# A change to a kernel

A Trainium2 kernel in Tile. Each change is traced through the code before it is run; then its result is given, and at the end why.

## The inputs

From the reference program:

~~~python
D_MODEL = 2048
BATCH = 1
SEQ = 256
DEPTH = 1
MEM_LEN = 256
RMS_EPS = 1e-6
MLSTM_HEADS = 4
MLSTM_WIDTH = D_MODEL // 2
MLSTM_V_DIM = MLSTM_WIDTH // MLSTM_HEADS
MLSTM_QK_DIM = MLSTM_V_DIM // 2
MLSTM_QK_WIDTH = MLSTM_HEADS * MLSTM_QK_DIM
MLSTM_CHUNK = 64
GATE_SOFTCAP = 15.0
RWKV_WIDTH = D_MODEL // 2
RWKV_HEAD = 64
RWKV_HEADS = RWKV_WIDTH // RWKV_HEAD
RWKV_DECAY_RANK = 64
RWKV_A_RANK = 64
RWKV_GATE_RANK = 160
RWKV_GN_EPS = 64e-5
MLSTM_COLS = (MLSTM_QK_WIDTH, MLSTM_QK_WIDTH, MLSTM_WIDTH, MLSTM_WIDTH, MLSTM_HEADS, MLSTM_HEADS)
RWKV_COLS = (RWKV_WIDTH, RWKV_WIDTH, RWKV_WIDTH, RWKV_DECAY_RANK, RWKV_A_RANK, RWKV_GATE_RANK)
MLSTM_TOTAL = sum(MLSTM_COLS)
RWKV_TOTAL = sum(RWKV_COLS)
GATE_TOTAL = 2 * D_MODEL
IN_COLS = MLSTM_TOTAL + RWKV_TOTAL + GATE_TOTAL
XATTN_HEADS = 4
XATTN_HEAD_DIM = 128
XATTN_WIDTH = XATTN_HEADS * XATTN_HEAD_DIM
D_FF = 4 * D_MODEL
CONV_WIDTH = 3
kernel_name = "hybrid_mlstm_rwkv7_gated_xattn_convffn"
~~~

The reference program's inputs, by name, type and shape:

~~~text
x: float32 [1, 256, 2048]
mem: float32 [1, 256, 2048]
mix_pre_norm: float32 [1, 2048]
w_in: float32 [1, 2048, 10536]
mlstm_b_i: float32 [1, 4]
mlstm_b_f: float32 [1, 4]
mlstm_head_norm: float32 [1, 1024]
rwkv_mu: float32 [1, 3360]
rwkv_w0: float32 [1, 1024]
rwkv_w_up: float32 [1, 64, 1024]
rwkv_a0: float32 [1, 1024]
rwkv_a_up: float32 [1, 64, 1024]
rwkv_g_up: float32 [1, 160, 1024]
rwkv_k_k: float32 [1, 1024]
rwkv_k_a: float32 [1, 1024]
rwkv_r_k: float32 [1, 16, 64]
rwkv_ln_g: float32 [1, 1024]
rwkv_ln_b: float32 [1, 1024]
w_branch_a: float32 [1, 1024, 2048]
w_branch_b: float32 [1, 1024, 2048]
w_mix_out: float32 [1, 2048, 2048]
mix_post_norm: float32 [1, 2048]
xattn_pre_norm: float32 [1, 2048]
mem_norm: float32 [1, 2048]
xattn_wq: float32 [1, 2048, 512]
xattn_wkv: float32 [1, 2048, 1024]
xattn_wo: float32 [1, 512, 2048]
xattn_post_norm: float32 [1, 2048]
ffn_pre_norm: float32 [1, 2048]
ffn_w_up: float32 [1, 2048, 16384]
ffn_conv_w: float32 [1, 3, 16384]
ffn_conv_b: float32 [1, 16384]
ffn_w_down: float32 [1, 8192, 2048]
ffn_post_norm: float32 [1, 2048]
~~~

## The kernel

This version passes the check below. Parts that the changes do not touch are left out, as marked.

~~~python
import math
from contextlib import ExitStack
import numpy as np
import concourse.bass as bass
import concourse.tile as tile
from concourse import mybir
F32 = mybir.dt.float32
F32R = mybir.dt.float32r
AF = mybir.ActivationFunctionType
ALU = mybir.AluOpType
AX = mybir.AxisListType
P = 128
D = 2048
S = 256
KD = D // P
EPS = 1e-6
# ... lines 17 to 19 left out
DFF = 8192
# ... lines 21 to 38 left out
class Meter:
    def __init__(self, eng, fixed, per):
        self.eng, self.fixed, self.per, self.spent = eng, fixed, per, 0.0
# ... lines 42 to 52 left out
class Spread:
    RATE_D, RATE_A, CAP = 600.0, 820.0, 1200.0
    def __init__(self, act, dve):
        self.act, self.dve = act, dve
        self.bulk, self.back, self.chains = [], [], []
        self.cd = self.ca = 0.0
        self.tick = 0
    def _piece(self, s):
# ... lines 61 to 63 left out
        except StopIteration:
            s["done"] = True
        self.cd -= self.dve.spent - d0
        self.ca -= self.act.spent - a0
        if s["done"]:
# ... lines 69 to 71 left out
    def add(self, gen, chain=0, phase=0, back=False, ahead_of=None):
        s = {"gen": gen, "done": False, "gap": chain, "next": self.tick + phase}
        if ahead_of in self.back:
            self.back.insert(self.back.index(ahead_of), s)
        else:
            (self.chains if chain else self.back if back else self.bulk).append(s)
        return s
    def half(self):
        self.tick += 1
        self.cd = min(self.cd + self.RATE_D, self.CAP)
        self.ca = min(self.ca + self.RATE_A, self.CAP)
        for s in self.bulk[:1] + self.back[:2]:
            if self.cd > 0 and self.ca > 0 and not s["done"]:
                had = self.cd, self.ca
                self._piece(s)
                if (self.cd, self.ca) != had:
                    break
        for s in list(self.chains):
            if self.tick >= s["next"] and self.cd > -700 and self.ca > -700:
                self._piece(s)
                s["next"] = self.tick + s["gap"]
# ... lines 93 to 95 left out
    def patience(self, s, n):
        for _ in range(n):
            if s["done"]:
                break
            yield
        self.need(s)
    def need(self, s):
        while s and not s["done"]:
            if s in self.bulk:
                self._piece(self.bulk[0])
            elif s in self.back:
                self._piece(self.back[0])
            else:
                self._piece(s)
# ... lines 110 to 113 left out
def _layer(ctx, tc, nc, d, dbg):
    act, dve = Meter(nc.scalar, 200.0, 0.83), Meter(nc.vector, 70.0, 1.04)
    pool, pe, sp = nc.gpsimd, nc.tensor, nc.sync
    side = Spread(act, dve)
    cp = ctx.enter_context(tc.tile_pool(name="cp", bufs=1))
    wp = ctx.enter_context(tc.tile_pool(name="wp", bufs=4))
    mp = ctx.enter_context(tc.tile_pool(name="mp", bufs=1))
    pp = ctx.enter_context(tc.tile_pool(name="pp", bufs=4, space=bass.MemoryType.PSUM))
    def U(name, shape=None, dt=F32):
        return mp.tile(shape or [P, 8, S], dt, tag="U", bufs=7, name=name)
    def T2(name, shape=None, dt=F32):
        return mp.tile(shape or [P, 2, S], dt, tag="T2", bufs=6, name=name)
    def big(name, shape=None, dt=F32):
        return mp.tile(shape or [P, KD, S], dt, tag="big", bufs=2, name=name)
    def hT(name):
        return mp.tile([P, KD, S], F32R, tag="hT", bufs=2, name=name)
    def C(name, tag, shape=None, dt=F32):
        return mp.tile(shape or [P, S], dt, tag=tag, bufs=1, name=name)
    def small(name, shape, bufs=2):
        return mp.tile(shape, F32, tag="sm_" + name, bufs=bufs, name=name)
    def acc(name, shape=None):
        return pp.tile(shape or [P, 512], F32, tag="acc", bufs=4, name=name)
    def aux(name, shape=None):
        return pp.tile(shape or [P, 512], F32, tag="aux", bufs=4, name=name)
    def mm(out, lhsT, rhs, start=True, stop=True):
        pe.matmul(out, lhsT, rhs, start=start, stop=stop, skip_group_check=True)
    def keep_warm(n):
        q = aux("warm", [P, P])
        for _ in range(n):
            mm(q, ones.broadcast_to((P, P)), ones.broadcast_to((P, P)))
    x0 = [U("x0"), U("x1")]
    xq = [x0[c // 4][:, c % 4 * 2:c % 4 * 2 + 2] for c in range(8)]
    par = cp.tile([P, NPAR], F32, name="par")
    act.dma_start(par[:, 0:16], d["par"][:, 0:16])
    act.dma_start(par[:, 16:NPAR], d["par"][:, 16:NPAR])
    con = cp.tile([P, NCON], F32, name="con")
    up = C("up", "bg0", [P, 1024])
    def pcol(n, i=0, w=1):
        return par[:, PC[n] + i:PC[n] + i + w]
    def ccol(n, w, o=0):
        return con[:, CC[n] + o:CC[n] + o + w]
    ident = ccol("id", 128)
# ... lines 156 to 161 stand in the diff
    bones = cp.tile([P, P], F32R, name="bones")
    bf = C("bf", "ysb0", [P, P])
    pool.memset(bf, 0.0)
    for e in range(2):
        pool.memset(bf[E2[e], e * 64:e * 64 + 64], 1.0)
    pool.tensor_copy(bones, bf)
    seg = C("seg", "m1")
    pool.memset(seg, 1.0)
    pool.memset(seg[:, 0:S:64], 0.0)
    om = cp.tile([P, 27], F32, name="om")
    oka = cp.tile([P, 8], F32, name="oka")
    def rstd_of(out, ss, n, eps=EPS):
        v = small("var", [P, 8])[:, 0:out.shape[1]]
        dve.tensor_scalar(v, ss, 1.0 / n, eps, op0=ALU.mult, op1=ALU.add)
        pool.tensor_tensor(out, v, mhalf[:, 0:out.shape[1]], op=ALU.pow)
    def tables(name):
        nc.scalar.preload_act_table_set(name)
        act.spent += 1280.0
    def split(hi, lo, src):
        act.copy(hi, src)
        dve.tensor_sub(lo, src, hi)
    def split_gain(hi, lo, src, g):
        act.activation(hi, src, AF.Identity, scale=g)
        dve.scalar_tensor_tensor(lo, src, g, hi, op0=ALU.mult, op1=ALU.subtract)
    def bc(ap, n):
        return ap.unsqueeze(1).broadcast_to((ap.shape[0], n, ap.shape[1]))
    class Stat:
        def __init__(self, name, tag="ysb1", sq="au"):
            self.name, self.tag, self.sq = name, tag, sq
            self.rc = cp.tile([P, 2], F32, name=name + "_c")
            self.n = 0
            self.done = False
        def start(self):
# ... lines 195 to 223 stand in the diff
            q = aux("stb", [P, S])
            for t in range(2):
                mm(q[:, t * P:(t + 1) * P], self.rc[:, t:t + 1].broadcast_to((P, P)), ident)
            return q
        def column_of_sums(self, n=1):
            self.fold()
            for _ in range(n):
                yield
            self.column()
            self.done = False
            for _ in range(n):
                yield
            self.done = True
        def finish(self, n=2):
            yield from self.column_of_sums(n)
            self.rb = cp.tile([P, S], F32, tag="strb", bufs=1, name=self.name + "_b")
            dve.tensor_copy(self.rb, self.row())
            yield
    blocks = []
    def block(kind, srcs, xs, evac, before=None, cols=512, pool_=None, pre=None, bankwise=False, tail=0):
        blocks.append(dict(kind=kind, srcs=srcs, xs=xs, evac=evac, before=before, cols=cols,
# ... lines 245 to 253 stand in the diff
            while self.nd <= min(upto, len(self.src) - 1):
                s = self.src[self.nd]
                if self.nd < 8:
                    r = self.sm[self.nd // 4][:, self.nd % 4]
                else:
                    r = wp.tile(list(s.shape), F32, tag="raw", bufs=3, name="raw")
                sp.dma_start(r, s)
                self.raw[self.nd] = r
                self.nd += 1
        def staged(self, name, r, i):
            k, c = r.shape[1:]
            up = i - len(self.src) + 384
            o = 0
            if self.kind[i] == "fm":
                o = 16 if i % (16 if up >= 0 else 4) else 24
            w = wp.tile([P, 1024 + 128], F32R, tag=name, bufs=4, name=name)
            return w[:, o:o + k * c].rearrange("p (k c) -> p k c", k=k)
        def hi(self, upto):
            while self.ns <= min(upto, len(self.src) - 1):
                self.dma(self.ns)
                r = self.raw[self.ns]
                wh = self.staged("wh", r, self.ns)
                nc.scalar.copy(wh, r)
                self.st[self.ns] = [wh, None]
                self.ns += 1
        def first(self):
            r, wh, wl = self.raw.pop(0), self.staged("wh", self.src[0], 0), self.staged("wl", self.src[0], 0)
            nc.vector.tensor_copy(wh[:, 0], r[:, 0])
            for kj in range(2):
                x_split(0, kj)
                if kj:
                    nc.scalar.copy(wh[:, 1], r[:, 1])
                nc.vector.tensor_sub(wl[:, kj], r[:, kj], wh[:, kj])
            self.st[0] = [wh, wl]
            self.ns = self.nl = 1
        def lo(self, upto):
            self.hi(upto)
            while self.nl <= min(upto, len(self.src) - 1):
                r = self.raw.pop(self.nl)
                wl = self.staged("wl", r, self.nl)
                nc.vector.tensor_sub(wl, r, self.st[self.nl][0])
                self.st[self.nl][1] = wl
                self.nl += 1
    def tm_products(o, t, c, wx, first, last):
        wh, wl, xh, xl = wx
        t = slice(t // P * P, t // P * P + P)
        c = slice(c, c + 512)
# ... lines 301 to 329 stand in the diff
                side.half()
                side.more = lambda: feed.hi(i + 2)
                ahead = b["xs"](k)
                feed.lo(i + 3)
                feed.dma(i + 6)
                wh, wl = feed.st.pop(i)
                for kj in range(s.shape[1]):
# ... lines 337 to 350 stand in the diff
                                        first, last)
                            if len(banks) == 4 and g == 1:
                                side.half()
                    k += 1
# ... lines 355 to 360 stand in the diff
                for s in tail:
                    w = feed.st.pop(i)
                    for kj in range(s.shape[1]):
# ... lines 364 to 386 stand in the diff
    xs0 = lambda k: (hh[:, k], hl[:, k])
    st0 = Stat("st0")
    def x_split(c, j):
        split_gain(hh[:, c * 2 + j], hl[:, c * 2 + j], xq[c][:, j], pcol("mixg", c * 2 + j))
    def x_piece(c):
        for j in range(2):
            x_split(c, j)
    def x_load(c):
        sp.dma_start(xq[c], d["x"][:, c * 2:c * 2 + 2])
    def pre_sm(ci, feed):
        if ci == 0:
            keep_warm(8)
            feed.first()
            for c in range(1, 3):
                x_piece(c)
                feed.lo(c)
        if ci + 3 < 8:
            x_piece(ci + 3)
        else:
            for c in range((ci - 5) * 2, (ci - 5) * 2 + 2):
                st0.add(xq[c])
        if ci == 4:
            sp.dma_start(con, d["con"])
    def pre_r0(ci, feed):
        if ci == 0:
            sp.dma_start(up[0:64], d["w_up"])
        if ci == 1:
            sp.dma_start(up[64:128], d["a_up"])
    M, tasks = {}, {}
    flip = [0]
    def PR():
        flip[0] += 1
        if flip[0] % 2:
            M["pr"] = C("pr", "bg1", [P, 2, 2, S])
        return M["pr"][:, 1 - flip[0] % 2]
    def shiftmix(out, pr, mi, rows=slice(0, P)):
        act.activation(out[rows], pr[rows], AF.Copy, scale=om[rows, mi:mi + 1])
        dve.scalar_tensor_tensor(out[rows, 1:S], pr[rows, 0:S - 1], pcol("mu", mi)[rows], out[rows, 1:S],
                                 op0=ALU.mult, op1=ALU.add)
    def sm_evac(ps):
        dve.tensor_scalar(om, pcol("mu", 0, 27), -1.0, 1.0, op0=ALU.mult, op1=ALU.add)
        dve.tensor_scalar(oka, pcol("ka", 0, 8), -1.0, 1.0, op0=ALU.mult, op1=ALU.add)
# ... lines 429 to 431 left out
        yield from st0.finish(3)
        pr = PR()
        dve.tensor_mul(pr, ps[0], bc(st0.rb, 2))
        wa, gl = C("wa", "m0"), T2("gl")
        gl0, gl1 = gl[:, 0], gl[:, 1]
        shiftmix(wa, pr[:, 0], 24)
        shiftmix(gl0, pr[:, 1], 25)
        yield
        pr = PR()
        dve.tensor_mul(pr[:, 0], ps[1][:, 0], st0.rb)
        shiftmix(gl1, pr[:, 0], 26, slice(0, 32))
        R = [T2("rows") for _ in range(4)]
        M["rows"] = R
        tasks["gates"] = side.add(gates(), chain=1)
        act.copy(R[0][0:4, 0], pr[32:36, 0])
        act.copy(R[0][0:4, 1], pr[64:68, 0])
# ... lines 448 to 450 left out
    def sm_rest(wa, gl0, gl1):
        hid = [C("xw", "mt1", dt=F32R), C("xa", "mt0", dt=F32R)]
        uh, ul = U("uh", [P, 2, 1024], F32R), C("ul", "au0", [P, 1024], F32R)
        for i, h in enumerate(hid):
            act.copy(h[E2[i]], wa[E2[i]])
            dve.tensor_sub(h[E2[1 - i]], wa[E2[i]], h[E2[i]])
            act.copy(uh[E2[i], i], up[E2[i]])
            yield
            act.copy(uh[E2[1 - i], i], up[E2[i]])
            dve.tensor_sub(ul[E2[i]], up[E2[i]], uh[E2[i], i])
            yield
        for i, (name, bias) in enumerate((("lw", "w0"), ("at", "a0"))):
            o = M[name] = U(name)
            for p4 in range(2):
                qs = [aux("zwa", [P, 2, S]) for _ in range(2)]
                for j in range(4):
                    c = slice((p4 * 4 + j) * P, (p4 * 4 + j + 1) * P)
                    mm(qs[j // 2][:, j % 2], uh[:, i, c], hid[i], start=(j % 2 == 0), stop=False)
                for j in range(4):
                    c = slice((p4 * 4 + j) * P, (p4 * 4 + j + 1) * P)
                    mm(qs[j // 2][:, j % 2], ul[E2[i], c], hid[i][E2[i]], start=False)
                for j in range(4):
                    p = p4 * 4 + j
                    act.activation(o[:, p], qs[j // 2][:, j % 2], AF.Sigmoid, bias=pcol(bias, p))
# ... lines 475 to 480 left out
    cols = cp.tile([P, 8, 4], F32, name="cols")
# ... lines 482 to 485 left out
    def gates():
# ... lines 487 to 505 left out
        src, alt = R4[4], R4[5]
        for s_ in (1, 2, 4, 8, 16, 32):
            dve.tensor_tensor(alt[:, :, s_:64], src[:, :, s_:64], src[:, :, 0:64 - s_], op=ALU.add)
            pool.tensor_copy(alt[:, :, 0:s_], src[:, :, 0:s_])
            src, alt = alt, src
# ... lines 511 to 514 left out
        src, alt = R4[2], R4[3]
        pool.tensor_copy(src, cl4)
        yield
        for s_ in (1, 2, 4, 8, 16, 32):
            dve.tensor_tensor(alt[:, :, s_:64], src[:, :, s_:64], src[:, :, 0:64 - s_], op=ALU.max)
            pool.tensor_copy(alt[:, :, 0:s_], src[:, :, 0:s_])
            src, alt = alt, src
# ... lines 522 to 546 left out
        for _ in range(4):
# ... lines 548 to 560 left out
        for _ in range(4):
# ... lines 562 to 584 left out
    def r_evac(hf):
        def gen(ps):
            if hf == 0:
                M["rr"] = U("rr")
            for g in range(2):
                pr = PR()
# ... lines 591 to 597 left out
    def k_evac(hf):
        def gen(ps):
# ... lines 600 to 603 left out
            for g in range(2):
                pr = PR()
# ... lines 606 to 618 left out
        KR, BK, at, lw, rr = M["KR"], M["BK"], M["at"], M["lw"], M["rr"]
# ... lines 620 to 640 left out
        act.activation(ep, cum, AF.Exp, scale=DECAY)
        yield
        act.activation(nr, nr, AF.Ln)
        act.activation(nr, nr, AF.Exp, scale=-0.5)
# ... lines 645 to 655 left out
        act.activation(nr, cum, AF.Exp, scale=-DECAY)
# ... lines 657 to 669 left out
        for _ in range(3):
# ... lines 671 to 676 left out
    def inverses():
# ... lines 678 to 684 left out
        for hc in range(4):
            hf, c0 = hc // 2, hc % 2 * 2
# ... lines 687 to 722 left out
    def v_evac(hf):
        def gen(ps):
            if hf == 0:
                M["vT"], M["vt"] = U("vT"), U("vt", [P, 2, 1024])
            for g in range(2):
                p0 = hf * 4 + g * 2
                pr = PR()
# ... lines 730 to 755 left out
    def rwkv(hf):
# ... lines 757 to 766 left out
        for c in range(4):
# ... lines 768 to 777 left out
            au = C("au", f"au{hf}", [P, 2, 2, 4, 64])
# ... lines 779 to 859 left out
            sq = bg[:, 0].rearrange("p (a b) -> p a b", a=8)
# ... lines 861 to 924 left out
    def mlstm():
# ... lines 926 to 929 left out
        for t in range(2):
            js = [0] if t == 0 else [0, 1]
# ... lines 932 to 942 left out
            for h2 in range(2):
# ... lines 944 to 950 left out
                ssh = small("ssh", [P, 2])
                jk = T2("jk")
                for j in range(2):
                    h = h2 * 2 + j
                    act.activation(jk[:, j], q[:, j], AF.Square, scale=rd[:, h:h + 1], accum_out=ssh[:, j:j + 1])
                r = small("rh", [P, 2])
                rstd_of(r, ssh, 256)
                dve.tensor_mul(r, r, rd[:, h2 * 2:h2 * 2 + 2])
                for j in range(2):
                    h = h2 * 2 + j
                    o = so[:, t, h * 256:(h + 1) * 256]
                    dve.scalar_tensor_tensor(o, q[:, j], r[:, j:j + 1], o, op0=ALU.mult, op1=ALU.mult)
# ... lines 963 to 965 left out
        for k2 in range(4):
            q = aux("haT", [P, 2, S])
# ... lines 968 to 975 left out
    def hb_split():
        side.need(o1["task"])
        gl0, gl1 = M["gl"]
        gup = [C("gup", f"au{i}", [P, 2, 512]) for i in range(2)]
        for i, w in enumerate(gup):
# ... lines 981 to 984 left out
        gs, g3 = T2("gs", dt=F32R), C("g3", "m0", dt=F32R)
        split(gs[:, 0], gs[:, 1], gl0)
        act.copy(g3[0:32], gl1[0:32])
        dve.tensor_sub(g3[32:64], gl1[0:32], g3[0:32])
        act.copy(g3[64:96], gl1[0:32])
        yield
        yield
        for p2 in range(4):
            if p2 % 2 == 0:
                w = gup[p2 // 2]
                wh, wl = C("gwh", "bg0", [P, 2, 512], F32R), C("gwl", "bg1", [P, 512], F32R)
                split(wh[:, 0], wl, w[:, 0])
                act.copy(wh[0:32, 1], w[0:32, 1])
                dve.tensor_sub(wh[64:96, 1], w[0:32, 1], wh[0:32, 1])
                act.copy(wh[32:64, 1], w[0:32, 1])
                for _ in range(4):
                    yield
            s2 = slice(p2 * 2, p2 * 2 + 2)
            q = aux("zg", [P, 2, S])
            for j in range(2):
                c = slice(p2 % 2 * 256 + j * P, p2 % 2 * 256 + j * P + P)
                mm(q[:, j], wh[:, 0, c], gs[:, 0], stop=False)
                mm(q[:, j], wh[:, 0, c], gs[:, 1], start=False, stop=False)
                mm(q[:, j], wl[:, c], gs[:, 0], start=False, stop=False)
                mm(q[:, j], wh[0:96, 1, c], g3[0:96], start=False)
# ... lines 1010 to 1012 left out
    def gate_evac(i, cb):
        def gen(ps):
            sg = [T2("sg") for _ in range(2)]
            M["sg", i, cb] = sg
            for g in range(2):
                dve.tensor_mul(sg[g], ps[g], bc(st0.rb, 2))
# ... lines 1019 to 1021 left out
    def br_evac(i, cb):
        def gen(ps):
# ... lines 1024 to 1028 left out
            for g in range(2):
                s2 = slice(cb * 4 + g * 2, cb * 4 + g * 2 + 2)
                pa = M["pa"][cb // 2][:, (cb % 2) * 4 + g * 2:(cb % 2) * 4 + g * 2 + 2]
                if i == 0:
                    dve.tensor_mul(pa, ps[g], sg[g])
                else:
                    dve.tensor_mul(sg[g], ps[g], sg[g])
                    dve.tensor_add(sg[g], sg[g], pa)
                    split(M["mg"][0][:, s2], M["mg"][1][:, s2], sg[g])
                yield
        return gen
    def y_evac(b, st, key, gname):
        def gen(ps):
# ... lines 1042 to 1061 stand in the diff
        return v[k2 // 4][:, (k2 % 4) * 2:(k2 % 4) * 2 + 2]
    class Residual:
        def __init__(self, st, key, st2, hi, lo, gname, early):
            self.a = (st, key, hi, lo, gname)
            self.early, self.stats = early, None
            self.st2, self.ready = st2, 0
            self.task = side.add(self.run(), chain=2 if early else 0)
        def run(self):
            st, key, hi, lo, gname = self.a
            z, xr = M[key], M["xr"]
            for _ in range(10):
                if st.done:
                    break
# ... lines 1075 to 1085 stand in the diff
                    act.activation(hi[:, k], part(xr, i)[:, j], AF.Identity, scale=pcol(gname, k))
                for j in js:
                    k = i * 2 + j
                    dve.scalar_tensor_tensor(lo[:, k], part(xr, i)[:, j], pcol(gname, k), hi[:, k],
                                             op0=ALU.mult, op1=ALU.subtract)
# ... lines 1091 to 1098 stand in the diff
            for j in range(2):
                dve.tensor_mul(a[:, j], a[:, j], rb)
            for j in range(2):
                dve.tensor_add(x[:, j], x[:, j], a[:, j])
            scale(1)
            parts(0)
# ... lines 1105 to 1119 stand in the diff
            if self.early:
                self.stats = side.add(self.squares(7), chain=1)
# ... lines 1122 to 1132 stand in the diff
                    break
                yield
# ... lines 1135 to 1141 stand in the diff
    for hf in range(2):
        block("fm", W("w_in", hf), xs0, r_evac(hf), pre=pre_r0 if hf == 0 else None)
    for hf in range(2):
        block("fm", W("w_in", 2 + hf), xs0, k_evac(hf))
    for hf in range(2):
        block("fm", W("w_in", 4 + hf), xs0, v_evac(hf))
    def drain_bulk():
        while side.bulk:
            side._piece(side.bulk[0])
    block("fm", W("w_in", 6), xs0, q_evac(0))
    block("fm", W("w_in", 7), xs0, q_evac(1), )
    for n in range(2):
        block("tm", W("w_in", 8 + n), xs0, vm_evac(n))
    for n in range(2):
        o1 = block("tm", W("w_in", 10 + n), xs0, o_evac(n))
    def need_hb():
        for hf in range(2):
            side.need(tasks[hf])
        side.need(tasks["hb"])
    sty = Stat("sty")
    stm = Stat("stm", "ysb0")
    def mem_prep():
        M["mh"], M["ml"] = hT("mh"), hT("ml")
        ts = []
        for c in range(10):
            if c % 2 == 0 and c < 8:
                ts.append(C("mem", f"bg{c // 2 % 2}", [P, 4, S]))
# ... lines 1169 to 1176 left out
        yield from stm.finish()
    def start_mem():
        tasks["mem"] = side.add(mem_prep(), chain=3)
    def gated(i, cb, before):
        xs = lambda k: (M[("ha", "hb")[i]][0][:, k], M[("ha", "hb")[i]][1][:, k])
        return block("fm", W("w_br", i * 4 + cb), xs, br_evac(i, cb), before=before)
    AHEAD = 2
    for i in range(2):
        for cb in range(4 + AHEAD):
            if cb >= AHEAD:
                before = None
                if cb == AHEAD:
                    before = need_hb if i else lambda: side.need(o1["task"])
                br = gated(i, cb - AHEAD, before)
            if cb < 4:
                block("fm", W("w_in", 12 + i * 4 + cb), xs0, gate_evac(i, cb))
    br["before"] = start_mem
    def load_x():
        M["xr"] = [U("xr0"), U("xr1")]
        for i in range(2):
            sp.dma_start(M["xr"][i], d["x"][:, i * 8:i * 8 + 8])
    def mo_xs(k):
        if k == 12:
            side.need(br["task"])
        return M["mg"][0][:, k], M["mg"][1][:, k]
    for b in range(4):
        block("fm", W("w_mo", b), mo_xs, y_evac(b, sty, "z1", "postg"),
              before=load_x if b == 1 else None)
    stx = Stat("stx")
    mxs = lambda k: (M["mh"][:, k], M["ml"][:, k])
    def start_res1():
# ... lines 1208 to 1225 stand in the diff
        for t in range(2):
            act.activation(M["xv"][t], ps[t], AF.Copy, scale=stm.rc[:, t:t + 1])
# ... lines 1228 to 1233 stand in the diff
            for g in list(live):
                try:
                    next(g)
                except StopIteration:
# ... lines 1238 to 1258 stand in the diff
        yield
        q = aux("xpT", [P, 2, S])
        for t in range(2):
            for mt in range(2):
                pe.transpose(q[:, mt, t * P:(t + 1) * P], pr[:, t, mt * P:(mt + 1) * P], ident)
# ... lines 1264 to 1270 stand in the diff
        for h2 in range(2):
            q = aux("xo", [P, 2, S])
            for j in range(2):
                h = h2 * 2 + j
                for mt in range(2):
                    mm(q[:, j], M["xv"][mt][:, h * P:(h + 1) * P], M["pT", h][:, mt], start=(mt == 0), stop=(mt == 1))
# ... lines 1277 to 1284 stand in the diff
        side.need(xv["task"])
        side.need(side.add(xo()))
    for b in range(4):
        xo3 = block("fm", W("w_xo", b), lambda k: (M["oT"][:, 0, k], M["oT"][:, 1, k]), y_evac(b, st3, "z2", "xpostg"),
              before=need_o if b == 0 else None, bankwise=b == 3)
    stf = Stat("stf")
    def start_ffn():
        M["cv"] = C("cv", "ysb0", [P, 4, P])
        act.dma_start(M["cv"], d["conv"])
        side.need(xo3["task"])
        M["res"] = Residual(st3, "z2", stf, hT("fh"), hT("fl"), "fg", False)
    M["ac"] = []
    def actile(k):
        while len(M["ac"]) <= (k // 16 if k < 32 else 2 + (k - 32) // 8):
            n = len(M["ac"])
            M["ac"].append(big("ac") if n < 2 else U("ac"))
        return M["ac"][k // 16][:, k % 16] if k < 32 else M["ac"][2 + (k - 32) // 8][:, (k - 32) % 8]
    def fu_evac(b):
        def gen(ps):
            us = [C("us", f"bg{g}", [P, 2, S]) for g in range(2)]
            tt = [[C("tg", f"m{j}") for j in range(2)], [C("tu", f"mt{j}") for j in range(2)]]
            cv = M["cv"]
            def base(i):
                for j in range(2):
                    f = i * 64 + b * 2 + j
                    act.activation(tt[i][j], us[i][:, j], AF.Identity, scale=cv[:, 2, f:f + 1], bias=cv[:, 3, f:f + 1])
            def taps(i):
                for j in range(2):
                    f = i * 64 + b * 2 + j
                    o, u = tt[i][j], us[i][:, j]
                    dve.scalar_tensor_tensor(o[:, 1:S], u[:, 0:S - 1], cv[:, 1, f:f + 1], o[:, 1:S],
                                             op0=ALU.mult, op1=ALU.add)
                    dve.scalar_tensor_tensor(o[:, 2:S], u[:, 0:S - 2], cv[:, 0, f:f + 1], o[:, 2:S],
                                             op0=ALU.mult, op1=ALU.add)
            if b == 0:
                yield from M["res"].wait(30)
                side.add(x_tokens(), chain=8)
            dve.tensor_mul(us[0], ps[0], bc(stf.rb, 2))
            yield
            base(0)
            dve.tensor_mul(us[1], ps[1], bc(stf.rb, 2))
# ... lines 1326 to 1332 left out
            yield
            for j in range(2):
                dve.tensor_mul(actile(b * 2 + j), tt[0][j], tt[1][j])
            yield
        return gen
    def fu_xs(b):
        def xs(k):
            if b == 31 and k == 12:
                asplit(0)
# ... lines 1342 to 1355 stand in the diff
                split(a[:, j], b_[:, j], actile((k + j) % 64))
                M["as"][k + j] = (a[:, j], b_[:, j])
        return M["as"][k]
    def ax(n):
        def xs(k):
            kk = n * 64 + k
            if kk == 58:
                side.need(fu["task"])
            if kk == 24:
# ... lines 1365 to 1369 left out
            return M["as"].pop(kk)
        return xs
    def x_tokens():
        M["xt"] = []
        for f in range(4):
            if f % 2 == 0:
                M["xt"].append(U("xt", [P, 2, 1024]))
            for t in range(2):
                q = aux("xt", [P, 4, P])
                for j in range(4):
                    k = f * 4 + j
                    pe.transpose(q[:, j], M["xr"][k // 8][:, k % 8, t * P:(t + 1) * P], ident)
                act.copy(M["xt"][f // 2][:, t, f % 2 * 512:f % 2 * 512 + 512], q.rearrange("p a b -> p (a b)"))
                yield
# ... lines 1384 to 1391 stand in the diff
                z = mp.tile([P, 2, 1024], F32, tag="hT", bufs=2, name="z3")
# ... lines 1393 to 1398 stand in the diff
            def gain(g):
                c = slice(g % 2 * 512, g % 2 * 512 + 512)
                dve.tensor_mul(z[:, g // 2, c], ps[g], M["gain"][:, n * 1024 + c.start:n * 1024 + c.stop])
            def finish(t):
                ss = small("sso", [P, 1], bufs=2)
                dve.tensor_reduce(ss, ssq[:, t], axis=AX.X, op=ALU.add)
                rstd_of(rco[:, t:t + 1], ss, D)
            def result(t, c):
                f = slice(c % 2 * 512, c % 2 * 512 + 512)
                x, z_ = M["xt"][c // 2][:, t, f], M["z3", c // 2][:, t, f]
                if t and c == 1:
                    act.activation(z_, z_, AF.Copy, scale=rco[:, t:t + 1])
                    pool.tensor_add(x, x, z_)
                else:
                    dve.scalar_tensor_tensor(x, z_, rco[:, t:t + 1], x, op0=ALU.mult, op1=ALU.add)
# ... lines 1414 to 1423 left out
            finish(0)
# ... lines 1425 to 1432 left out
            finish(1)
# ... lines 1434 to 1438 left out
    for n in range(2):
        block("tm", W("w_fd", n), ax(n), fd_evac(n), cols=1024, pool_=acc if n else aux,
              tail=3 if n else 0)
    run()
    drain_bulk()
def _blocks(w, cols):
    k, n = w.shape
    kp = 1024 // cols
    return np.ascontiguousarray(w.reshape(k // (P * kp), kp, P, n // cols, cols).transpose(3, 0, 2, 1, 4))
# ... lines 1448 to 1458 left out
def prepare(i):
# ... lines 1460 to 1462 left out
    feat = lambda v: np.ascontiguousarray(v.reshape(S, KD, P).transpose(2, 1, 0))
# ... lines 1464 to 1504 left out
    fu = f["ffn_w_up"][0].reshape(D, 2, 32, 256).transpose(0, 2, 1, 3).reshape(D, 2 * DFF)
# ... lines 1506 to 1520 left out
~~~

## The check

Each version is built for the chip and then run in the instruction-level simulator with its race detector on. The run must end, and the outputs must be finite and agree with the reference within bounds. A version can fail by a data race, a semaphore race, a deadlock, NaN or inf, wrong values, a read of memory that it has not written, or a refusal by the build. The simulator fills memory that was never written with NaN and refuses most reads of bytes that still belong to an earlier tile. Tile gives a tile its slot at its first write; tiles of one tag take their slots in the order in which the code first writes them, while other ready work may be reordered; a deadlock over slots is found when the kernel is built.

## Change 1, to the kernel above

~~~diff
--- before.py
+++ after.py
@@ -156,6 +156,8 @@
     E2 = [slice(0, 64), slice(64, 128)]
     mhalf = cp.tile([P, 16], F32, name="mhalf")
     pool.memset(mhalf, -0.5)
+    epsc = mhalf[:, 15:16]
+    pool.memset(epsc, EPS)
     act.activation(mhalf[:, 0:1], mhalf[:, 0:1], AF.Copy)
     ones = cp.tile([P, 1], F32, name="ones")
     pool.memset(ones, 1.0)
@@ -195,29 +197,34 @@
             self.acc = C(self.name, self.tag, [P, 2, S])
         def square(self):
             return C("sq", f"{self.sq}{self.n % 2}", [P, 2, S])
-        def add(self, src, eng=None):
+        def add(self, src):
             if self.n == 0:
                 self.start()
                 act.activation(self.acc, src, AF.Square)
             else:
                 q = self.square()
                 act.activation(q, src, AF.Square)
-                (eng or dve).tensor_add(self.acc, self.acc, q)
+                dve.tensor_add(self.acc, self.acc, q)
             self.n += 1
         def fold(self):
             dve.tensor_add(self.acc[:, 0], self.acc[:, 0], self.acc[:, 1])
-            self.parts = [self.acc[:, 0]]
-        def last(self, src, tag):
+        def last(self, src, tag, meanwhile):
             self.fold()
-            q = C("sql", tag, [P, 2, S])
-            act.activation(q, src, AF.Square)
-            self.parts += [q[:, 0], q[:, 1]]
+            sq = C("sql", tag, [P, 2, S])
+            for j in range(2):
+                act.activation(sq[:, j], src[:, j], AF.Square)
+            q = aux("stb", [P, S])
+            for i, v in enumerate((self.acc[:, 0], sq[:, 0], sq[:, 1])):
+                mm(q, ones.broadcast_to((P, P)), v, start=(i == 0), stop=(i == 2))
+            meanwhile()
+            self.rb = cp.tile([P, S], F32, tag="strb", bufs=1, name=self.name + "_b")
+            act.activation(self.rb, q, AF.Ln, scale=1.0 / D, bias=epsc)
+            act.activation(self.rb, self.rb, AF.Exp, scale=-0.5)
+            self.done = True
         def column(self):
             q = aux("st", [P, 2])
-            for i, v in enumerate(self.parts):
-                for t in range(2):
-                    mm(q[:, t:t + 1], v[:, t * P:(t + 1) * P], ones, start=(i == 0 and t == 0),
-                       stop=(i == len(self.parts) - 1))
+            for t in range(2):
+                mm(q[:, t:t + 1], self.acc[:, 0, t * P:(t + 1) * P], ones, start=(t == 0))
             rstd_of(self.rc, q, D)
             self.done = True
         def row(self):
@@ -245,9 +252,9 @@
                            pool=pool_ or acc, pre=pre, task=None, bankwise=bankwise, tail=tail))
         return blocks[-1]
     class Feed:
-        def __init__(self):
-            self.src = [s for b in blocks for s in b["srcs"]]
-            self.kind = [b["kind"] for b in blocks for s in b["srcs"]]
+        def __init__(self, order):
+            self.kind = [k for k, s in order]
+            self.src = [s for k, s in order]
             self.raw, self.st, self.nd, self.ns, self.nl = {}, {}, 0, 0, 0
             self.sm = [big(f"wsm{i}", [P, 4, 2, 384]) for i in range(2)]
         def dma(self, upto):
@@ -301,29 +308,49 @@
         mm(o, xh[:, t], wh[:, c], start=first, stop=False)
         mm(o, xl[:, t], wh[:, c], start=False, stop=False)
         mm(o, xh[:, t], wl[:, c], start=False, stop=last)
+    def visits():
+        out = []
+        for b in blocks:
+            n = len(b["srcs"])
+            if b is xv:
+                out.append((b, 0, 3))
+            elif b is xq_:
+                out += [(b, 0, n), (xv, 3, len(xv["srcs"]))]
+            elif b is entry[0]:
+                out += [(v, c, c + 1) for c in range(n) for v in entry]
+            elif b is not entry[1]:
+                out.append((b, 0, n))
+        return out
     def run():
-        feed = Feed()
+        order = visits()
+        feed = Feed([(b["kind"], s) for b, c0, c1 in order for s in b["srcs"][c0:c1]])
         for c in range(8):
             x_load(c)
             feed.dma(c)
         i = 0
-        pend = []
-        for b in blocks:
-            if len(pend) >= 2:
-                side.need(pend[-2])
-            if b["before"]:
-                b["before"]()
-            nm = b["cols"] // P
-            if b["kind"] == "fm":
-                banks = [b["pool"]("fm", [P, 2, S]) for _ in range((nm + 1) // 2)]
-            else:
-                banks = [b["pool"]("tm") for _ in range(2 * (b["cols"] // 512))]
+        pend, ring = [], []
+        for b, c0, c1 in order:
+            if c0 == 0:
+                if len(pend) >= 2 and b["pool"] is acc:
+                    side.need(pend[-2])
+                if b["before"]:
+                    b["before"]()
+                n = (b["cols"] // P + 1) // 2 if b["kind"] == "fm" else 2 * (b["cols"] // 512)
+                b["banks"], b["k"] = [], 0
+                for _ in range(n):
+                    if b["pool"] is acc:
+                        if len(ring) >= 4:
+                            side.need(ring[-4]["task"])
+                        ring.append(b)
+                    b["banks"].append(b["pool"](b["kind"], [P, 2, S] if b["kind"] == "fm" else None))
+            banks, nm, k = b["banks"], b["cols"] // P, b["k"]
             nk = sum(s.shape[1] for s in b["srcs"])
-            k = 0
-            nt = len(b["srcs"]) if b["bankwise"] else b["tail"]
+            srcs, tail = b["srcs"][c0:c1], []
+            end = c1 == len(b["srcs"])
+            nt = (len(srcs) if b["bankwise"] else b["tail"]) if end else 0
             if nt:
-                b["srcs"], tail = b["srcs"][:-nt], b["srcs"][-nt:]
-            for ci, s in enumerate(b["srcs"]):
+                srcs, tail = srcs[:-nt], srcs[-nt:]
+            for ci, s in enumerate(srcs):
                 if b["pre"]:
                     b["pre"](ci, feed)
                 feed.lo(i + 1)
@@ -337,14 +364,19 @@
                     xh, xl = b["xs"](k) if kj else ahead
                     first, last = k == 0, k == nk - 1
                     if b["kind"] == "fm":
+                        steps = []
                         for m in range(nm):
                             o = banks[m // 2][:, m % 2]
                             a, c = wh[:, kj, m * P:(m + 1) * P], wl[:, kj, m * P:(m + 1) * P]
-                            mm(o, a, xh, start=(first and m % 2 == 0), stop=False)
-                            mm(o, a, xl, start=False, stop=False)
-                            mm(o, c, xh, start=False, stop=last)
-                            if nm == 8 and m == 3:
-                                side.half()
+                            steps.append([(o, a, xh, first and m % 2 == 0, False), (o, c, xh, False, last),
+                                          (o, a, xl, False, False)])
+                        if first and entry and b is entry[0]:
+                            steps = [[v[0] for v in steps], [v[1] for v in steps], [v[2] for v in steps]]
+                        else:
+                            steps = [[v[0], v[2], v[1]] for v in steps]
+                        for v in steps:
+                            for w in v:
+                                mm(*w)
                     else:
                         for g, o in enumerate(banks):
                             tm_products(o, g * P * 512 // b["cols"], g * 512 % b["cols"], (wh[:, kj], wl[:, kj], xh, xl),
@@ -355,6 +387,7 @@
                     if kj + 1 < s.shape[1]:
                         side.half()
                 i += 1
+            b["k"] = k
             if nt:
                 feed.lo(i + nt - 1)
                 steps = []
@@ -364,23 +397,32 @@
                         steps.append((w[0][:, kj], w[1][:, kj]) + tuple(b["xs"](k)))
                         k += 1
                     i += 1
+                n = len(steps)
                 for g, o in enumerate(banks):
-                    for si, (wh, wl, xh, xl) in enumerate(steps):
-                        if b["kind"] == "tm":
+                    if b["kind"] == "tm":
+                        for si, (wh, wl, xh, xl) in enumerate(steps):
                             tm_products(o, g * P * 512 // b["cols"], g * 512 % b["cols"], (wh, wl, xh, xl), False,
-                                        si == len(steps) - 1)
-                        for m in range(2 if b["kind"] == "fm" else 0):
+                                        si == n - 1)
+                            if si % 2:
+                                side.half()
+                    else:
+                        turns = [(si, m) for si in range(n) for m in range(2)]
+                        if g + 1 == len(banks):
+                            turns.sort(key=lambda v: v[1])
+                        for ti, (si, m) in enumerate(turns):
+                            wh, wl, xh, xl = steps[si]
                             c = slice((g * 2 + m) * P, (g * 2 + m + 1) * P)
-                            mm(o[:, m], wh[:, c], xh, start=(b["bankwise"] and si == 0 and m == 0), stop=False)
+                            mm(o[:, m], wh[:, c], xh, start=(b["bankwise"] and ti == 0), stop=False)
                             mm(o[:, m], wh[:, c], xl, start=False, stop=False)
-                            mm(o[:, m], wl[:, c], xh, start=False, stop=si == len(steps) - 1)
-                        if si % 2:
-                            side.half()
+                            mm(o[:, m], wl[:, c], xh, start=False, stop=si == n - 1)
+                            if ti % 4 == 3:
+                                side.half()
                     if g == 0:
                         feed.lo(i + 1)
                 feed.dma(i + 4)
-            b["task"] = side.add(b["evac"](banks))
-            pend.append(b["task"])
+            if end:
+                b["task"] = side.add(b["evac"](banks))
+                pend.append(b["task"])
     def W(name, blk):
         return [d[name][blk, c] for c in range(d[name].shape[1])]
     hh, hl = hT("hh"), hT("hl")
@@ -1042,20 +1084,23 @@
             if b == 0:
                 M[key] = [U("z0"), U("z1")]
             z = M[key][b // 2]
-            late = b == 3 and key == "z2"
-            if late:
-                st.add(ps[0])
-                st.last(ps[1], "bg0")
-                st.column()
-            for g in range(2):
-                if not late:
-                    st.add(ps[g])
-                for j in range(2):
+            def carry(g, js=(0, 1)):
+                for j in js:
                     m = (b % 2) * 4 + g * 2 + j
                     act.activation(z[:, m], ps[g][:, j], AF.Copy, scale=pcol(gname, b * 4 + g * 2 + j))
-                if g or not late:
-                    yield
-            if b == 3 and not late:
+            if b == 3 and key == "z2":
+                st.add(ps[0])
+                carry(0)
+                st.last(ps[1], "bg0", lambda: carry(1, (0,)))
+                yield
+                carry(1, (1,))
+                yield
+                return
+            for g in range(2):
+                st.add(ps[g])
+                carry(g)
+                yield
+            if b == 3:
                 yield from st.column_of_sums()
         return gen
     def part(v, k2):
@@ -1075,11 +1120,11 @@
                 yield
             while not st.done:
                 side._piece(side.bulk[0])
-            if not self.early:
-                keep_warm(2)
-            rb = st.row()
-            if not self.early:
-                keep_warm(4)
+            if self.early:
+                rb = st.row()
+            else:
+                rb = st.rb
+                keep_warm(5)
             def parts(i, js=(0, 1)):
                 for j in js:
                     k = i * 2 + j
@@ -1091,8 +1136,8 @@
                 self.ready = i + 1
             def scale(i):
                 dve.tensor_mul(part(z, i), part(z, i), bc(rb, 2))
-            def add(i, eng):
-                eng.tensor_add(part(xr, i), part(xr, i), part(z, i))
+            def add(i):
+                dve.tensor_add(part(xr, i), part(xr, i), part(z, i))
             if self.early:
                 yield
             a, x = part(z, 0), part(xr, 0)
@@ -1105,15 +1150,15 @@
             yield
             for i in range(1, 8):
                 if i == 1:
-                    add(1, dve)
+                    add(1)
                 if i < 7:
                     scale(i + 1)
-                    add(i + 1, pool)
+                    add(i + 1)
                 parts(i)
                 if i == 1 and not self.early:
                     side.more()
                 if self.early:
-                    self.st2.add(part(xr, i - 1), pool)
+                    self.st2.add(part(xr, i - 1))
                 elif i == 6:
                     self.stats = side.add(self.squares(0), chain=1)
                 yield
@@ -1122,11 +1167,14 @@
                 yield
         def squares(self, i0):
             for i in range(i0, 8):
-                self.st2.add(part(M["xr"], i), pool)
+                self.st2.add(part(M["xr"], i))
                 yield
             for _ in range(2):
                 yield
-            yield from self.st2.finish(2)
+            if self.early:
+                yield from self.st2.column_of_sums(2)
+            else:
+                yield from self.st2.finish(2)
         def wait(self, n):
             for _ in range(n):
                 if self.stats and self.stats["done"]:
@@ -1135,7 +1183,7 @@
             side.need(self.task)
             side.need(self.stats)
         def tile(self, k):
-            n = min(k // 2 + 3, 8)
+            n = min(k // 2 + (3 if self.early else 2), 8)
             side.until(self.task, lambda: self.ready >= n)
             return self.a[2][:, k], self.a[3][:, k]
     block("fm", [d["w_sm"][c] for c in range(8)], xs0, sm_evac, cols=384, pre=pre_sm)
@@ -1208,18 +1256,18 @@
         side.need(tasks["mem"])
         M["qh"] = big("qh", dt=F32R), big("ql", dt=F32R)
         M["res"] = Residual(sty, "z1", stx, M["qh"][0], M["qh"][1], "xg", True)
+        tables("natural_log_exp_and_others")
     def kx_evac(ps):
         M["kT"] = [T2("kT") for _ in range(2)]
         for g in range(2):
             dve.tensor_mul(M["kT"][g], ps[g], bc(stm.rb, 2))
         yield
     def qx_evac(ps):
-        yield from M["res"].wait(8)
         M["qT"] = [T2("qT") for _ in range(2)]
         for g in range(2):
-            dve.tensor_mul(M["qT"][g], ps[g], bc(stx.rb, 2))
-            yield
+            act.copy(M["qT"][g], ps[g])
         tasks["sm"] = side.add(stagger([softmax(h) for h in range(4)]), chain=1)
+        yield
     def vx_evac(ps):
         xv = C("xv", "bg0", [P, 2, 512])
         M["xv"] = [xv[:, t] for t in range(2)]
@@ -1228,6 +1276,10 @@
         yield
     def stagger(gens):
         live, left = [], list(gens)
+        live.append(left.pop(0))
+        next(live[0])
+        yield
+        yield from M["res"].wait(4)
         while live or left:
             if left:
                 live.append(left.pop(0))
@@ -1238,21 +1290,25 @@
                     live.remove(g)
             yield
     def softmax(h):
-        sc = 128 ** -0.5
         qT, kT = M["qT"], M["kT"]
         q = aux("xsc", [P, 2, S])
         for t in range(2):
             mm(q[:, t], qT[h // 2][:, h % 2, t * P:(t + 1) * P], kT[h // 2][:, h % 2])
-        mx = small("mx", [P, 2])
+        mx = small("mx", [P, 2], bufs=4)
         dve.tensor_reduce(mx, q, axis=AX.X, op=ALU.max)
-        dve.tensor_scalar(mx, mx, -sc, None, op0=ALU.mult)
         yield
         if h == 0:
+            yield from M["res"].wait(4)
             M["spr"] = C("spr", "bg1", [P, 2, 2, S])
+            M["sx"] = small("sx", [P, 2, 2], bufs=1)
+            for i, sc in enumerate((128 ** -0.5, -128 ** -0.5)):
+                dve.tensor_scalar(M["sx"][:, i], stx.rc, sc, None, op0=ALU.mult)
+        sx = M["sx"]
+        dve.tensor_mul(mx, mx, sx[:, 1])
         pr = M["spr"][:, h % 2]
         ps_ = small("psum", [P, 2])
         for t in range(2):
-            act.activation(pr[:, t], q[:, t], AF.Exp, scale=sc, bias=mx[:, t:t + 1], accum_out=ps_[:, t:t + 1])
+            act.activation(pr[:, t], q[:, t], AF.Exp, scale=sx[:, 0, t:t + 1], bias=mx[:, t:t + 1], accum_out=ps_[:, t:t + 1])
         dve.reciprocal(ps_, ps_)
         for t in range(2):
             dve.tensor_scalar(pr[:, t], pr[:, t], ps_[:, t:t + 1], None, op0=ALU.mult)
@@ -1264,7 +1320,7 @@
         if h % 2 == 0:
             M["pTs", h // 2] = C("pT", f"au{h // 2}", [P, 2, 2, S])
         M["pT", h] = M["pTs", h // 2][:, h % 2]
-        dve.tensor_copy(M["pT", h], q)
+        act.copy(M["pT", h], q)
         yield
     def xo():
         M["oT"] = U("oT", [P, 2, 4, S], F32R)
@@ -1277,8 +1333,8 @@
             split(M["oT"][:, 0, h2 * 2:h2 * 2 + 2], M["oT"][:, 1, h2 * 2:h2 * 2 + 2], q)
             yield
     block("fm", W("w_xk", 0), mxs, kx_evac, before=start_res1)
-    block("fm", W("w_xq", 0), lambda k: M["res"].tile(k), qx_evac)
-    xv = block("tm", W("w_xv", 0), mxs, vx_evac)
+    xv = block("tm", W("w_xv", 0), mxs, vx_evac, tail=2)
+    xq_ = block("fm", W("w_xq", 0), lambda k: M["res"].tile(k), qx_evac)
     st3 = Stat("st3")
     def need_o():
         side.need(tasks["sm"])
@@ -1342,14 +1398,17 @@
                 asplit(2)
             return M["res"].tile(k)
         return xs
+    entry = []
     for b in range(32):
         fu = block("fm", W("w_fu", b), fu_xs(b), fu_evac(b),
               before=start_ffn if b == 0 else None, pool_=aux if b == 2 else acc)
+        if b < 2:
+            entry.append(fu)
     M["as"] = {}
     def asplit(k):
         if k not in M["as"]:
             n = k // 2
-            a = mp.tile([P, 1024 + 128], F32R, tag=f"au{n % 2}", bufs=1, name="as")[:, 112:112 + 1024]
+            a = mp.tile([P, 1024 + 128], F32R, tag=f"au{n % 2}", bufs=1, name="as")[:, 0:1024]
             a = a.rearrange("p (i j s) -> p i j s", i=2, j=2)
             a, b_ = a[:, 0], a[:, 1]
             for j in range(2):
@@ -1384,8 +1443,6 @@
     def load_gain():
         M["gain"] = mp.tile([P, D], F32, tag="hT", bufs=2, name="gain")
         sp.dma_start(M["gain"], d["fpg"].partition_broadcast(P))
-    ssq = small("ssq", [P, 2, 4], bufs=1)
-    rco = small("rco", [P, 2], bufs=1)
     def fd_evac(n):
         def gen(ps):
             if n:
@@ -1393,6 +1450,9 @@
             else:
                 z = U("z3", [P, 2, 1024])
             M["z3", n] = z
+            if n == 0:
+                M["ssq"], M["rco"] = small("ssq", [P, 2, 4], bufs=1), small("rco", [P, 2], bufs=1)
+            ssq, rco = M["ssq"], M["rco"]
             def squares(g):
                 jk = T2("jk", [P, 512])
                 act.activation(jk, ps[g], AF.Square, accum_out=ssq[:, g // 2, n * 2 + g % 2:n * 2 + g % 2 + 1])
~~~

### Trace

1. The hunks, in order.
   - `epsc` is column 15 of `mhalf`, set to EPS.
   - `Stat.add` loses `eng`. `last` now sums through PE into an aux bank and writes an `strb` tile. `column` reads only `acc[:, 0]`.
   - `Feed` takes an order. `visits()` splits xv as 0..3 and 3..8 around xq_, and interleaves two fu blocks.
   - `run` gains `ring`, stored banks, stored `k`, and a reordered first step for `entry[0]`. The tail loop gets `turns`.
   - `y_evac` gets `carry`. `Residual` uses `st.rb` when late, uses DVE adds only, and its late `tile` margin becomes 2.
   - The early Residual ends in `column_of_sums`. A table preload follows it.
   - q is left unscaled, softmax scales through `sx`, and `stagger` waits. `mx` has 4 bufs.
   - xv has tail 2. `as` starts at 0. `ssq` and `rco` are made inside the evac.

2. `pool.memset(epsc, EPS)` follows the full memset on one tile, so the write after write is tracked. Who else reads column 15? `rstd_of` reads `mhalf[:, 0:out.shape[1]]`, and its `v` is cut from [P, 8], so it reads at most columns 0..7. Other uses may stand in left-out lines; none is printed. The ACT bias is a [128,1] SBUF operand, which is legal.

3. Visits by hand.
   - With cols=512, `kp` is 2, so a D-row weight has 8 sources. xv gives (0,3) and then (3,8), xq_ gives (0,8), and entry gives 16 one-source visits.
   - Every source occurs once. `Feed` is built from the same `order`, so index i in `feed.st` matches the loop's i.
   - `entry[1]` is skipped by the `elif`, and all names are bound before `run()` is called.

4. Does `k` survive a split? `b["k"] = k` is stored after the main sources.
   - xv's first visit ends at k=6. Its second resumes at 6 and does 3 sources to 12, then the tail does 2 sources, k 12..15, with `first` False and stop at `si == n - 1`.
   - fu0 and fu1 alternate k 0..1, 2..3, up to 14..15. `last` is k == 15. Each block's banks are allocated only at `c0 == 0`.

5. Acc slots: four.
   - For xk the ring holds mo2, mo2, mo3, mo3, so both banks wait on mo2's task.
   - For xv both banks wait on mo3. For xq_ both `ring[-4]` are xk. For xo0 they are xv, whose task is set at its end visit, before xo0.
   - fu0 takes from xo2 and fu1 from xo3. fu2 is aux. fu3 takes from fu0. fd1's four banks meet fu30 or fu31.
   - Does any `ring[-4]` name a block without a task? The only open blocks are xv during xq_ and fu0 during fu1. They sit at -2 and -1 there, then at most at -4 once finished. Each evacuation is thus issued before its slot's successor writes.

6. Aux slots: fu2 holds two, with `need(pend[-2])` skipped.
   - fu0's evac waits for stf's sums, which use one aux tile at a time, and `x_tokens` uses one. Two slots remain for them.
   - fu3 calls `side.need(pend[-2])`, which is fu1, so fu0's and fu1's evacs are issued first.
   - fd0 takes four. `x_tokens` has 8 pieces at 8 ticks each and began near fu3, so it is long finished.

7. Weight slots: `wh` and `wl` have 4 bufs.
   - In the xv tail, `feed.lo(i + nt - 1)` brings two. After i advances by 2, `feed.lo(i + 1)` brings two more, four in all.
   - Raw: `feed.dma(i + 4)` holds i+2..i+4, which is three, equal to bufs=3.

8. The first step of fu0 is regrouped.
   - The first list is `a*xh` for m 0..3, with start True at m=0 and m=2. Each start clears its bank's bits before m=1 and m=3 write there, so those overwrite.
   - `c*xh` and `a*xl` then add. Other steps are listed as v[0], v[2], v[1], the old order. fu1 starts in its own banks.

9. The bankwise tail for xo3: 2 sources make n=4.
   - The last bank's sorted turns are (0,0),(1,0),(2,0),(3,0),(0,1) and on. Start is at ti 0 only.
   - Does m=1 then add onto old data? The Trainium skill's PSUM page says a `first_mm` clears the whole 2 KiB bank's bits, and m=0 sets only its own columns. The first write of m=1 finds clear bits and overwrites.

10. `last`.
    - `fold()` leaves the sum of 12 + 2 chunk squares in `acc[:, 0]`. `sq` has both halves of ps[1].
    - The lhsT is ones of [P, P] and each v is [P, 256], so q[m, s] is the column sum on every partition. It is one group with a single start.
    - Ln(q/2048 + eps) and then Exp(-0.5·) gives the rstd, laid out as `row()` gives it. `carry` reads every half of both banks exactly once across its three calls.

11. `strb` has one buffer.
    - stm.rb is last read by `kx_evac`, which `ring[-4]` forces before xq_. Then comes st3.rb.
    - Its last reader is `scale(7)` at i=6, issued before `squares(0)` is added in that same trip. stf.rb is written by `finish` later. The order holds with no cycle.
    - `sql` takes bg0 from `xv`, whose readers in `xo()` were issued in `need_o`.

12. Does the late Residual read `st.rb` before it exists? `start_ffn` runs `side.need(xo3["task"])` first. In `tile`, chunk k needs ready ≥ k//2+1, and the margin of 2 gives k//2+2 capped at 8. At k=15 that is 8, reached by `parts(7)`.

13. The softmax algebra.
    - `q[:, t]` has query tokens on partitions, and `stx.rc[:, t:t + 1]` is per token in the same layout.
    - rc is positive, so the max of unscaled scores times -sc·rc is the right bias. The scale is `sx[:, 0, t:t+1]`, a [P,1] operand.
    - `sx` is written in softmax(0) after `res.wait(4)`, before softmax(1) reads it, since `live` is stepped in order. `column_of_sums(2)` writes rc before `done`.
    - Four `mx` buffers and at most a few aux banks are live.

14. Can a generator re-enter itself? `stagger` is a chain and calls `side.need` on Residual's task and stats, which are other chains. Residual may step `side.bulk[0]`, which no longer waits on Residual in `qx_evac`. `tasks["sm"]` exists at `need_o`, since xo0's `pend[-2]` is xq_.

15. The other reads.
    - `stx.rb` and `self.parts` have no printed user left. `ssq` and `rco` are made at n=0 and fetched through `M` at n=1.
    - The `as` view 0:1024 fits in 1152 columns.
    - DVE adds on `xr` replace Pool adds, with SBUF operands. SBUF growth is some tens of bytes.
    - The skill's ScalarE page says the `natural_log_exp_and_others` set has both Exp and Ln, and missing loads are placed by the back end.

16. Weighing: no fault follows from the printed lines. The riskiest new access is the resumed xv group with xq_ between its halves; `b["banks"], b["k"]` and the `ring[-4]` need close it. The leftover risk is a hidden reader of `mhalf` column 15, or the space total. The forecast is that the version passes.

Verdict before the run: it passes the check (chance of passing: 82 in 100).

### Result

The version passed the check. It also gave the right result on a Trainium2 chip.

## Why change 1 passed

A near version deadlocked:

~~~text
DeadlockException: Deadlock detected!
Tile raw_9510 (needed by I-9511, InstDMACopy from kernel.py::267) is waiting for a slot of tag 'raw' (without tag= or offset=, a tile's tag is its name) of pool 'wp' (bufs=3); all of that tag's slots are held by raw_9422, raw_9452, raw_9482.
Tile mx_9504 (needed by I-9505, InstTensorReduce from kernel.py::51) is waiting for a slot of tag 'sm_mx' of pool 'mp' (bufs=2); all of that tag's slots are held by mx_9476, mx_9493.
If the tiles on a line above must be live at the same time, raise bufs= for their tag or give some of them another tag.
  line 1573, in kernel: with tile.TileContext(nc) as tc:
~~~

From that version to this one:

~~~diff
--- before.py
+++ after.py
@@ -157,7 +157,7 @@
     mhalf = cp.tile([P, 16], F32, name="mhalf")
     pool.memset(mhalf, -0.5)
+    epsc = mhalf[:, 15:16]
+    pool.memset(epsc, EPS)
     act.activation(mhalf[:, 0:1], mhalf[:, 0:1], AF.Copy)
-    epsc = cp.tile([P, 1], F32, name="epsc")
-    pool.memset(epsc, EPS)
     ones = cp.tile([P, 1], F32, name="ones")
     pool.memset(ones, 1.0)
@@ -1277,4 +1277,8 @@
     def stagger(gens):
         live, left = [], list(gens)
+        live.append(left.pop(0))
+        next(live[0])
+        yield
+        yield from M["res"].wait(4)
         while live or left:
             if left:
@@ -1291,9 +1295,9 @@
         for t in range(2):
             mm(q[:, t], qT[h // 2][:, h % 2, t * P:(t + 1) * P], kT[h // 2][:, h % 2])
-        mx = small("mx", [P, 2])
+        mx = small("mx", [P, 2], bufs=4)
         dve.tensor_reduce(mx, q, axis=AX.X, op=ALU.max)
         yield
-        yield from M["res"].wait(4)
-        if "sx" not in M:
+        if h == 0:
+            yield from M["res"].wait(4)
             M["spr"] = C("spr", "bg1", [P, 2, 2, S])
             M["sx"] = small("sx", [P, 2, 2], bufs=1)
~~~

The place most easily broken is the wait for the residual statistics inside the staggered softmax heads. Each head writes `mx` with `dve.tensor_reduce(mx, q, ...)` and finishes with it only after that wait.

In the near version every head ran `yield from M["res"].wait(4)` after its reduce, while `stagger` started one more head per turn over `mx` with two buffers. The third reduce needed a slot whose remaining users, `dve.tensor_mul(mx, mx, sx[:, 1])` and the Exp bias, are issued later. The message shows this: mx_9504 waits, and mx_9476 and mx_9493 hold both slots. That reduce also blocks later DVE work, the `wl` subtractions among it, which likely explains raw_9510 waiting too.

Here `next(live[0])` starts head 0 alone, and `yield from M["res"].wait(4)` in `stagger` holds the others back. Afterwards head 0's own wait returns without yielding, so each head uses its `mx` on its second step, before the head two places on starts. `bufs=4` gives all four heads a slot besides. The wait in `stagger` alone looks sufficient (not run). `bufs=4` alone does not: the heads waiting after their reduce would each still hold an `xsc` tile, up to all four `aux` slots, while the statistics they wait for need an `aux` tile of their own. The rule comes from the message and the code: where each engine issues its instructions in the order written, a slot's first write must not be issued ahead of the holder's last use on the same queue.

The trace in hindsight. The forecast was right. Step 13 decided it, but only by "Four `mx` buffers and at most a few aux banks are live"; it did not follow how many heads stand between reduce and use, and step 14 looked at re-entry and at whether `tasks["sm"]` exists.

Step 7 is false in "`feed.lo(i + nt - 1)` brings two" and "brings two more": the preceding main trip's `feed.lo(i + 3)` has already staged three tiles, so with `nt` 2 the first call brings none and the second brings one. The total of four stands.

Steps 2 and 16 left `mhalf` column 15 and the space total open; the pass settles both for the build and check. The ring and split-group reasoning of steps 4 and 5 recounts correctly.

To carry over. When staggered generators gain a wait between a tile's first write and its last use, count how many can stand in that gap and compare with the tag's `bufs`, including on which queue the blocked write sits.
